# A change to a kernel

A Trainium2 kernel in Tile for eight cores. Each change is traced through the code before it is run; then its result is given, and at the end why.

## The inputs

From the reference program:

~~~python
D_MODEL = 1024
BATCH = 1
SEQ = 512
DEPTH = 1
MIX_WIDTH = 512
RG_BLOCKS = 8
RG_BLOCK = MIX_WIDTH // RG_BLOCKS
RG_C = 8.0
CONV_WIDTH = 4
SB_HEADS = 8
SB_HEAD_DIM = MIX_WIDTH // SB_HEADS
Q_BLOCK = 128
HG_HEADS = 4
HG_KEY_DIM = MIX_WIDTH // HG_HEADS
HG_VAL_DIM = MIX_WIDTH // HG_HEADS
HG_CHUNK = 64
D_FF = 4 * D_MODEL
N_BRANCH = 3
N_NORMS = 4
EPS = 1e-6
LB_FLOOR = 1e-30
IN_WIDTHS = (MIX_WIDTH,) * 8 + (D_MODEL,) * 3
D_IN = 8 * MIX_WIDTH + 3 * D_MODEL
kernel_name = "hybrid_rglru_stickbreak_hgrn2_trunk"
_drawn_inputs = setup_float32
def setup_float32(seed: int = 0) -> dict:
    key = jax.random.key(0)
    ks = jax.random.split(key, 20)
    f32 = jnp.float32
    nrm = lambda k, s: jax.random.normal(k, s, f32)
    x = nrm(ks[0], (BATCH, SEQ, D_MODEL))
    ln_gains = 1.0 + 0.02 * nrm(ks[1], (DEPTH, N_NORMS, D_MODEL))
    w_in = nrm(ks[2], (DEPTH, D_MODEL, D_IN)) * D_MODEL ** -0.5
    conv_w = nrm(ks[3], (DEPTH, CONV_WIDTH, MIX_WIDTH)) * CONV_WIDTH ** -0.5
    conv_b = 0.01 * nrm(ks[4], (DEPTH, MIX_WIDTH))
    rg_w_a = nrm(ks[5], (DEPTH, RG_BLOCKS, RG_BLOCK, RG_BLOCK)) * RG_BLOCK ** -0.5
    rg_b_a = 0.01 * nrm(ks[6], (DEPTH, MIX_WIDTH))
    rg_w_x = nrm(ks[7], (DEPTH, RG_BLOCKS, RG_BLOCK, RG_BLOCK)) * RG_BLOCK ** -0.5
    rg_b_x = 0.01 * nrm(ks[8], (DEPTH, MIX_WIDTH))
    u = jax.random.uniform(ks[9], (DEPTH, MIX_WIDTH), f32, minval=0.9, maxval=0.999)
    p = u ** (1.0 / RG_C)
    rg_lambda = jnp.log(p) - jnp.log1p(-p)
    lb_logits = 0.1 * nrm(ks[10], (DEPTH, MIX_WIDTH))
    hgrn_norm = 1.0 + 0.02 * nrm(ks[11], (DEPTH, HG_VAL_DIM))
    w_branch = nrm(ks[12], (DEPTH, N_BRANCH, MIX_WIDTH, D_MODEL)) * MIX_WIDTH ** -0.5
    w_out = nrm(ks[13], (DEPTH, D_MODEL, D_MODEL)) * D_MODEL ** -0.5
    w_up = nrm(ks[14], (DEPTH, D_MODEL, D_FF)) * D_MODEL ** -0.5
    w_down = nrm(ks[15], (DEPTH, D_FF, D_MODEL)) * D_FF ** -0.5
    return {"x": x, "ln_gains": ln_gains, "w_in": w_in, "conv_w": conv_w, "conv_b": conv_b,
            "rg_w_a": rg_w_a, "rg_b_a": rg_b_a, "rg_w_x": rg_w_x, "rg_b_x": rg_b_x,
            "rg_lambda": rg_lambda, "lb_logits": lb_logits, "hgrn_norm": hgrn_norm,
            "w_branch": w_branch, "w_out": w_out, "w_up": w_up, "w_down": w_down}
def setup_float32(seed=0):
    import zlib
    import numpy as np
    out = dict(_drawn_inputs(seed))
    spreads = {}
    factors = {}
    for name, (base, spread) in spreads.items():
        noise = np.random.default_rng([zlib.crc32(name.encode()), seed]).standard_normal(out[name].shape)
        drawn = base * np.exp(spread * noise) if base else spread * noise
        out[name] = __import__('jax').numpy.asarray(drawn.astype(out[name].dtype))
    for name, factor in factors.items():
        out[name] = (out[name] * factor).astype(out[name].dtype)
    return out
def setup_inputs():
    return {k: jnp.asarray(v).astype(jnp.bfloat16) for k, v in setup_float32(0).items()}
~~~

## The kernel

This version passes the check below. Lines that stand in the diff are not repeated here, as marked.

~~~python
import math
from concourse import mybir
import concourse.bass as bass
from concourse.masks import make_identity
bf = mybir.dt.bfloat16
f32 = mybir.dt.float32
AF = mybir.ActivationFunctionType
ALU = mybir.AluOpType
G8 = [list(range(8))]
ALLC = ("core_a", "core_b", "hbm")
def input_shard_spec():
    return {
        "w_up": (None, None, ALLC),
        "w_down": (None, ALLC, None),
        "conv_w": (None, None, ALLC),
        "conv_b": (None, ALLC),
        "rg_w_a": (None, ALLC, None, None),
        "rg_w_x": (None, ALLC, None, None),
        "rg_b_a": (None, ALLC),
        "rg_b_x": (None, ALLC),
        "rg_lambda": (None, ALLC),
        "hgrn_norm": (None, "hbm"),
    }
def kernel(tc, ins, outs):
    nc = tc.nc
    out = outs[0]
    ds = bass.ds
# ... lines 28 to 122 stand in the diff
            ms = sb.tile([128, 1], f32, name=f"ms{b}")
            V.tensor_scalar(out=ms[:], in0=ssq[:], scalar1=1.0 / 1024, scalar2=1e-6, op0=ALU.mult, op1=ALU.add)
            inv = sb.tile([128, 1], f32, name=f"inv{b}")
            P.tensor_tensor(out=inv[:], in0=ms[:], in1=nhalf[:], op=ALU.pow)
            xs = sb.tile([128, 1024], bf, name="xs", bufs=2)
            V.tensor_scalar(out=xs[:], in0=xb[b][:], scalar1=inv[:], scalar2=None, op0=ALU.mult)
            tp = ps([128, 8, 128], bf)
            for k in range(8):
# ... lines 131 to 141 stand in the diff
                    T.matmul(pst[:, t], win[:, k, c0:c0 + 128], hT[:, k, t], start=(k == 0), stop=(k == 7))
            for k in range(8):
                T.matmul(vps[:, b, :], hT[:, k, t], win[:, k, 256:384], start=(k == 0), stop=(k == 7))
        def proj(c0):
            p_ = ps([128, 512])
# ... lines 147 to 152 stand in the diff
        S.activation(out=kk[:], in_=fps[:], func=AF.Sigmoid, scale=-1.0)
# ... lines 154 to 172 stand in the diff
            Kv = Kr[:].rearrange("p (n two m) -> p n two m", two=2, m=m)
            P.tensor_copy(out=Lv[:, :, 0, :], in_=Kv[:, :, 0, :])
            S.copy(out=Lv[:, :, 1, :], in_=Qv[:, :, 1, :])
            Lt[m] = L
# ... lines 177 to 198 stand in the diff
        V.tensor_copy(out=hgnf[64:128, :], in_=hgn[64:128, :])
        V.scalar_tensor_tensor(out=y[:, 3, :], in0=rgps[64:128, :], scalar=hgnf[64:128, :], in1=sg[64:128, :],
                               op0=ALU.mult, op1=ALU.mult)
        cwf = sb.tile([64, 4], f32, name="cwf")
        P.tensor_copy(out=cwf[:], in_=cw[:])
        dg = sb.tile([64, 4, 128], bf, name="dg")
        for k in range(4):
            for h in range(2):
                P.tensor_scalar(out=dg[:, k, h * 64:(h + 1) * 64], in0=ident[0:64, 0:64], scalar1=cwf[:, k:k + 1],
                                scalar2=None, op0=ALU.mult)
        cbf = sb.tile([128, 1], f32, name="cbf")
# ... lines 210 to 342 stand in the diff
            inc = cc.remote_dma_broadcast_einops(yr[:], y[:].rearrange("p c (s f) -> p c s f", s=8), remote_sem=rcv,
                                                 rearrange="R p c S f -> S p R c f")
            cc.wait_inc(rcv, inc, acquire=[yr[:]])
        yK = sb.tile([128, 4, 4, 64], bf, name="yK")
        yrv = yr[:].rearrange("p (j two) c f -> p j two c f", two=2)
        V.tensor_copy(out=yK[0:64], in_=yrv[:, :, 0])
        V.tensor_copy(out=yK[64:128], in_=yrv[:, :, 1])
        osq = sb.tile([128, 4, 64], bf, name="osq")
        V.tensor_tensor(out=osq[:], in0=yK[:, :, 2, :], in1=yK[:, :, 2, :], op=ALU.mult)
# ... lines 352 to 363 stand in the diff
        tt = sb.tile([128, 8, 64], f32, name="tt", tag="Kr")
        for br in range(3):
            bp = ps([128, 8, 64])
            for c in range(8):
                for j in range(4):
                    rhs = yc[:, j, :] if br == 2 else yK[:, j, br, :]
                    T.matmul(bp[:, c, :], wb[:, br, j, c * 128:(c + 1) * 128], rhs, start=(j == 0), stop=(j == 3))
            gsl = grv[:, br * 8:(br + 1) * 8, :]
            if br == 0:
                V.tensor_tensor(out=mg[:], in0=bp[:], in1=gsl, op=ALU.mult)
            else:
                V.tensor_tensor(out=tt[:], in0=bp[:], in1=gsl, op=ALU.mult)
                V.tensor_tensor(out=(mg if br == 1 else mT)[:], in0=mg[:], in1=tt[:], op=ALU.add)
        op_ = ps([128, 512])
        for c in range(8):
            for h in range(2):
                T.matmul(op_[h * 64:(h + 1) * 64, :], mT[:, c, :], wo[:, c, h * 512:(h + 1) * 512],
                         start=(c == 0), stop=(c == 7))
        def rnorm(src, tag):
            jk = sb.tile([128, 512], bf, name="jk")
            s1 = sb.tile([128, 1], f32, name=f"s1{tag}")
            S.activation(out=jk[:], in_=src, func=AF.Square, accum_out=s1[:])
# ... lines 386 to 393 stand in the diff
        V.scalar_tensor_tensor(out=x1[:], in0=op_[:], scalar=r1[:], in1=gb[:, 0, :], op0=ALU.mult, op1=ALU.mult)
        V.tensor_tensor(out=x1[:], in0=x1[:], in1=xo[:], op=ALU.add)
        r2 = rnorm(x1[:], "b")
        h2 = sb.tile([128, 512], bf, name="h2")
        V.scalar_tensor_tensor(out=h2[:], in0=x1[:], scalar=r2[:], in1=gb[:, 1, :], op0=ALU.mult, op1=ALU.mult)
        tp = ps([128, 4, 2, 64], bf)
        for c in range(4):
            T.transpose(tp[:, c].rearrange("p h f -> p (h f)"), h2[:, c * 128:(c + 1) * 128], ident[:])
        h2T = sb.tile([128, 2, 4, 64], bf, name="h2T")
        V.tensor_copy(out=h2T[:].rearrange("p h c f -> p c h f"), in_=tp[:])
        ha = sb.tile([128, 8, 8, 64], bf, name="ha")
        with tc.collective(replica_groups=G8, shared_outs=[ha[:]], sems=1, stream="a") as cc:
            (rcv,) = cc.sems
            inc = cc.remote_dma_broadcast_einops(ha[:], h2T[:].rearrange("p h c f -> p (h c) f"), remote_sem=rcv,
                                                 repeat="R p k f -> S p R k f")
            cc.wait_inc(rcv, inc, acquire=[ha[:]])
        u = sb.tile([128, 4, 512], bf, name="u")
        for c in range(4):
            up = ps([128, 512])
            for k in range(8):
                T.matmul(up[:].rearrange("p (r f) -> p r f", r=8), wu[:, k, c * 128:(c + 1) * 128], ha[:, :, k, :],
                         start=(k == 0), stop=(k == 7))
            rl = sb.tile([128, 512], bf, name="rl", bufs=2)
            S.activation(out=rl[:], in_=up[:], func=AF.Relu)
            V.tensor_tensor(out=u[:, c, :], in0=rl[:], in1=rl[:], op=ALU.mult)
        dd = sb.tile([128, 8, 512], bf, name="dd", tag="big8")
        for s in range(8):
            dp = ps([128, 512])
            for c in range(4):
                for h in range(2):
                    T.matmul(dp[h * 64:(h + 1) * 64, :], u[:, c, s * 64:(s + 1) * 64], wd[:, c, h * 512:(h + 1) * 512],
                             start=(c == 0), stop=(c == 3))
            if s % 2:
                V.tensor_copy(out=dd[:, s, :], in_=dp[:])
            else:
                S.copy(out=dd[:, s, :], in_=dp[:])
        dr = sb.tile([128, 8, 512], bf, name="dr", tag="big16")
        with tc.collective(replica_groups=G8, shared_outs=[dr[:]], sems=1, stream="a") as cc:
            (rcv,) = cc.sems
            inc = cc.remote_dma_broadcast_einops(dr[:], dd[:], remote_sem=rcv, rearrange="R p S f -> S p R f")
            cc.wait_inc(rcv, inc, acquire=[dr[:]])
        mp = ps([128, 512])
        for r in range(8):
            T.matmul(mp[:], ident[:], dr[:, r, :], start=(r == 0), stop=(r == 7))
        r3 = rnorm(mp[:], "c")
        yo = sb.tile([128, 512], bf, name="yo")
        yt = sb.tile([128, 512], f32, name="yt", tag="sf")
        V.scalar_tensor_tensor(out=yt[:], in0=mp[:], scalar=r3[:], in1=gb[:, 2, :], op0=ALU.mult, op1=ALU.mult)
        V.tensor_tensor(out=yo[:], in0=yt[:], in1=x1[:], op=ALU.add)
        yall = sb.tile([128, 8, 512], bf, name="yall", tag="big24")
        with tc.collective(replica_groups=G8, shared_outs=[yall[:]], sems=1, stream="a") as cc:
            (rcv,) = cc.sems
            inc = cc.remote_dma_broadcast_einops(yall[:], yo[:], remote_sem=rcv, repeat="R p f -> S p R f")
            cc.wait_inc(rcv, inc, acquire=[yall[:]])
        for h in range(2):
            (nc.sync if h == 0 else nc.scalar).dma_start(
                out=out[0].rearrange("(r f) (h c) -> h f r c", r=8, h=2)[h], in_=yall[h * 64:(h + 1) * 64])
~~~

## The check

Each version is built for the chip and then run in the instruction-level simulator with its race detector on. The run must end, and the outputs must be finite and agree with the reference within bounds. A version can fail by a data race, a semaphore race, a deadlock, NaN or inf, wrong values, a read of memory that it has not written, or a refusal by the build. The simulator fills memory that was never written with NaN and refuses most reads of bytes that still belong to an earlier tile. Tile gives a tile its slot at its first write; tiles of one tag take their slots in the order in which the code first writes them, while other ready work may be reordered; a deadlock over slots is found when the kernel is built. The race detector takes semaphore waits and drains, with what follows from them, as order. Queue order serves between TensorE's matmuls and transposes, except in the row-tile case below; on another engine it does not order a compute instruction's write after an earlier compute instruction's read, whatever the distance. It also counts as data races, when nothing orders them, two engines on one PSUM bank and 32-partition quadrant, reads included; two matmuls from different row tiles of one tiling mode into one bank and quadrant; and two Pool instructions in which different Q7 cores both read or both write the same 16 partitions, the cores being counted from each operand's start partition. A wait on an engine's compute instruction covers its earlier compute instructions. Most reads of SBUF or PSUM bytes last written under another tensor's name are refused, padding included.

## Change 1, to the kernel above

~~~diff
--- before.py
+++ after.py
@@ -28,95 +28,91 @@
     V, S, P, T = nc.vector, nc.scalar, nc.gpsimd, nc.tensor
     x = ins["x"][0]
     w_in = ins["w_in"][0]
-    pid = nc.partition_id()
-    with tc.sbuf_pool(name="sb", bufs=1) as sb, tc.psum_pool(name="ps", bufs=8) as pp, \
-            tc.manual_schedule(engines={mybir.EngineType.PE}):
+    with tc.sbuf_pool(name="sb", bufs=1) as sb, tc.psum_pool(name="ps", bufs=6) as pp, \
+            tc.psum_pool(name="acc", bufs=1) as pa, \
+            tc.manual_schedule(engines={mybir.EngineType.PE, mybir.EngineType.Activation}):
         def ps(shape, dt=f32):
             return pp.tile(shape, dt, name="bank")
-        xb = [sb.tile([128, 1024], bf, name=f"x{b}") for b in range(4)]
+        xb = [sb.tile([128, 1024], bf, name=f"xin{b}") for b in range(4)]
+        lam = sb.tile([64, 1], bf, name="lam")
+        with nc.allow_non_contiguous_dma(reason="small per-channel vectors"):
+            nc.scalar.dma_start(out=lam[:], in_=ins["rg_lambda"][0].rearrange("(p o) -> p o", o=1))
+        for b in range(4):
+            nc.sync.dma_start(out=xb[b][:], in_=x[b * 128:(b + 1) * 128, :])
+        pid = nc.partition_id()
         win = sb.tile([128, 8, 1024], bf, name="win", tag="big16")
         head = pid // 2
         def wload(eng, c0, n, off):
             eng.dma_start(out=win[:, :, c0:c0 + n],
                           in_=w_in[:, ds(off, n)].rearrange("(k p) n -> p k n", p=128))
-        for b in range(4):
-            nc.sync.dma_start(out=xb[b][:], in_=x[b * 128:(b + 1) * 128, :])
+        g0 = sb.tile([128, 8], bf, name="g0")
+        cw = sb.tile([64, 4], bf, name="cw")
+        cb = sb.tile([128, 1], bf, name="cb")
+        bax = sb.tile([128, 1], bf, name="bax")
+        hgn = sb.tile([128, 1], bf, name="hgn")
+        wax = sb.tile([64, 128], bf, name="wax")
+        with nc.allow_non_contiguous_dma(reason="small per-channel vectors"):
+            nc.scalar.dma_start(out=g0[:], in_=ins["ln_gains"][0, 0].rearrange("(k p) -> p k", p=128))
         wload(nc.scalar, 0, 128, head * 128 + 2560)
-        wload(nc.scalar, 128, 128, head * 128 + 2048)
+        wload(nc.sync, 128, 128, head * 128 + 2048)
         wload(nc.sync, 256, 64, pid * 64 + 1536)
         wload(nc.sync, 320, 64, pid * 64 + 3072)
         wload(nc.sync, 384, 64, pid * 64 + 512)
         wload(nc.sync, 448, 64, pid * 64 + 1024)
         wload(nc.sync, 512, 64, pid * 64)
         wload(nc.sync, 576, 64, pid * 64 + 3584)
-        wload(nc.sync, 640, 384, pid * 384 + 4096)
-        g0 = sb.tile([128, 8], bf, name="g0")
-        cw = sb.tile([64, 4], bf, name="cw")
-        cb = sb.tile([128, 1], bf, name="cb")
-        bax = sb.tile([128, 1], bf, name="bax")
-        lam = sb.tile([64, 1], bf, name="lam")
-        hgn = sb.tile([128, 1], bf, name="hgn")
-        wax = sb.tile([64, 128], bf, name="wax")
         with nc.allow_non_contiguous_dma(reason="small per-channel vectors"):
-            nc.scalar.dma_start(out=g0[:], in_=ins["ln_gains"][0, 0].rearrange("(k p) -> p k", p=128))
             nc.sync.dma_start(out=cw[:], in_=ins["conv_w"][0].rearrange("k p -> p k"))
             for h in range(2):
                 nc.sync.dma_start(out=cb[h * 64:(h + 1) * 64, :], in_=ins["conv_b"][0].rearrange("(p o) -> p o", o=1))
             nc.sync.dma_start(out=bax[0:64, :], in_=ins["rg_b_a"][0].rearrange("(p o) -> p o", o=1))
             nc.sync.dma_start(out=bax[64:128, :], in_=ins["rg_b_x"][0].rearrange("(p o) -> p o", o=1))
-            nc.sync.dma_start(out=lam[:], in_=ins["rg_lambda"][0].rearrange("(p o) -> p o", o=1))
             nc.sync.dma_start(out=hgn[64:128, :], in_=ins["hgrn_norm"][0].rearrange("(p o) -> p o", o=1))
         nc.sync.dma_start(out=wax[:, 0:64], in_=ins["rg_w_a"][0, 0])
         nc.sync.dma_start(out=wax[:, 64:128], in_=ins["rg_w_x"][0, 0])
+        wload(nc.sync, 640, 384, pid * 384 + 4096)
         wb = sb.tile([128, 3, 4, 1024], bf, name="wb", tag="big24")
         for br in range(3):
             nc.sync.dma_start(out=wb[:, br], in_=ins["w_branch"][0, br].rearrange("(j p) n -> p j n", p=128))
         wo = sb.tile([128, 8, 1024], bf, name="wo")
         nc.sync.dma_start(out=wo[:], in_=ins["w_out"][0].rearrange("(k p) n -> p k n", p=128))
-        wu = sb.tile([128, 8, 512], bf, name="wu")
-        nc.sync.dma_start(out=wu[:], in_=ins["w_up"][0].rearrange("(k p) n -> p k n", p=128))
-        wd = sb.tile([128, 4, 1024], bf, name="wd")
-        nc.sync.dma_start(out=wd[:], in_=ins["w_down"][0].rearrange("(k p) n -> p k n", p=128))
         xo = sb.tile([128, 512], bf, name="xo")
         gb = sb.tile([128, 3, 512], bf, name="gb")
         for h in range(2):
             nc.sync.dma_start(out=xo[h * 64:(h + 1) * 64, :], in_=x[ds(pid * 64, 64), h * 512:(h + 1) * 512])
             nc.sync.dma_start(out=gb[h * 64:(h + 1) * 64],
                               in_=ins["ln_gains"][0, 1:4, h * 512:(h + 1) * 512][None].to_broadcast([64, 3, 512]))
+        wu = sb.tile([128, 8, 512], bf, name="wu")
+        nc.sync.dma_start(out=wu[:], in_=ins["w_up"][0].rearrange("(k p) n -> p k n", p=128))
+        wd = sb.tile([128, 4, 1024], bf, name="wd")
+        nc.sync.dma_start(out=wd[:], in_=ins["w_down"][0].rearrange("(k p) n -> p k n", p=128))
+        zerom = sb.tile([128, 512], bf, name="zerom")
+        V.memset(zerom[:], 0.0)
         ident = sb.tile([128, 128], bf, name="ident")
         make_identity(nc, ident[:])
         nhalf = sb.tile([128, 1], f32, name="nhalf")
         P.memset(nhalf[:], -0.5)
         epst = sb.tile([128, 1], f32, name="epst")
         P.memset(epst[:], 1e-6)
-        onesm = sb.tile([128, 128], bf, name="onesm")
-        P.memset(onesm[:], 1.0)
-        zerom = sb.tile([128, 64], bf, name="zerom")
-        P.memset(zerom[:], 0.0)
-        tri = sb.tile([128, 128], bf, name="tri")
-        P.affine_select(out=tri[:], in_=onesm[:], pattern=[[-1, 128]], compare_op=ALU.is_gt, fill=0.0,
-                        base=0, channel_multiplier=1)
-        pair = sb.tile([128, 128], f32, name="pair")
-        P.memset(pair[:], 0.0)
-        for o in (0, 64, -64):
-            P.affine_select(out=pair[:], in_=pair[:], pattern=[[-1, 128]], compare_op=ALU.not_equal, fill=1.0,
-                            base=o, channel_multiplier=1)
-        masks = sb.tile([128, 8, 128], bf, name="masks")
-        P.tensor_copy(out=masks[:, 0, :], in_=ident[:])
-        P.memset(masks[:, 1:8, :], 0.0)
-        for i in range(7):
-            m = 1 << i
-            v = masks[:, 1 + i, :].rearrange("p (n two m) -> p n two m", two=2, m=m)[:, :, 1, :]
-            o = onesm[:].rearrange("p (n two m) -> p n two m", two=2, m=m)[:, :, 1, :]
-            n = 128 // (2 * m)
-            P.affine_select(out=v, in_=o, pattern=[[-2 * m, n], [0, m]], compare_op=ALU.is_ge, fill=0.0,
-                            base=0, channel_multiplier=1)
-            P.affine_select(out=v, in_=v, pattern=[[2 * m, n], [0, m]], compare_op=ALU.is_gt, fill=0.0,
-                            base=m, channel_multiplier=-1)
+        warm = ps([128, 512])
+        for _ in range(14):
+            T.matmul(warm[:], zerom[:, 0:128], zerom[:], start=True, stop=True)
+        lamf = sb.tile([64, 1], f32, name="lamf")
+        V.tensor_copy(out=lamf[:], in_=lam[:])
+        la = sb.tile([64, 1], f32, name="la")
+        S.activation(out=la[:], in_=lamf[:], func=AF.Abs)
+        S.activation(out=la[:], in_=la[:], func=AF.Exp, scale=-1.0)
+        S.activation(out=la[:], in_=la[:], func=AF.Ln, bias=1.0)
+        dsg = sb.tile([64, 1], f32, name="dsg")
+        S.activation(out=dsg[:], in_=lamf[:], func=AF.Sigmoid)
         g0f = sb.tile([128, 8], f32, name="g0f")
         V.tensor_copy(out=g0f[:], in_=g0[:])
         hT = sb.tile([128, 8, 512], bf, name="hT", tag="big8")
-        for b in range(4):
+        fps = ps([128, 512])
+        qps = ps([128, 512])
+        vi = sb.tile([128, 4, 128], bf, name="vi")
+        vps = ps([128, 4, 128])
+        def norm_block(b):
             junk = sb.tile([128, 1024], bf, name="junk", bufs=2)
             ssq = sb.tile([128, 1], f32, name=f"ssq{b}")
             S.activation(out=junk[:], in_=xb[b][:], func=AF.Square, accum_out=ssq[:])
@@ -131,11 +127,7 @@
                 T.transpose(tp[:, k, :], xs[:, k * 128:(k + 1) * 128], ident[:])
             V.tensor_tensor(out=hT[:, :, b * 128:(b + 1) * 128], in0=tp[:],
                             in1=g0f[:, :, None].to_broadcast([128, 8, 128]), op=ALU.mult)
-        fps = ps([128, 512])
-        qps = ps([128, 512])
-        vi = sb.tile([128, 4, 128], bf, name="vi")
-        vps = ps([128, 4, 128])
-        for b in range(4):
+        def fqv(b):
             t = slice(b * 128, (b + 1) * 128)
             for pst, c0 in ((fps, 0), (qps, 128)):
                 for k in range(8):
@@ -147,6 +139,14 @@
             for k in range(8):
                 T.matmul(p_[:], win[:, k, c0:c0 + 128], hT[:, k, :], start=(k == 0), stop=(k == 7))
             return p_
+        norm_block(0)
+        norm_block(1)
+        fqv(0)
+        norm_block(2)
+        fqv(1)
+        norm_block(3)
+        fqv(2)
+        fqv(3)
         sf = sb.tile([128, 512], f32, name="sf")
         S.activation(out=sf[:], in_=fps[:], func=AF.Sigmoid)
         kk = sb.tile([128, 512], bf, name="kk")
@@ -154,19 +154,38 @@
         sq = sb.tile([128, 512], bf, name="sq")
         S.activation(out=sq[:], in_=qps[:], func=AF.Sigmoid)
         S.copy(out=vi[:], in_=vps[:])
+        E = sb.tile([128, 512], f32, name="E1")
+        V.tensor_scalar(out=E[:], in0=sf[:], scalar1=1e-30, scalar2=None, op0=ALU.add)
         qq = sb.tile([128, 512], bf, name="qq")
         V.tensor_tensor(out=qq[:], in0=qps[:], in1=sq[:], op=ALU.mult)
-        E = sb.tile([128, 512], f32, name="E1")
-        V.tensor_scalar(out=E[:], in0=sf[:], scalar1=1e-30, scalar2=None, op0=ALU.add)
         Qr = sb.tile([128, 512], f32, name="Qr")
         V.tensor_tensor(out=Qr[:], in0=qq[:], in1=E[:], op=ALU.mult)
         Kr = sb.tile([128, 512], f32, name="Kr")
         P.tensor_copy(out=Kr[:], in_=kk[:])
         qkps = proj(384)
         rgps = proj(512)
+        onesm = sb.tile([128, 128], bf, name="onesm")
+        P.memset(onesm[:], 1.0)
+        negm = sb.tile([128, 128], bf, name="negm")
+        P.affine_select(out=negm[:], in_=zerom[:, 0:128], pattern=[[-1, 128]], compare_op=ALU.is_gt, fill=-1e30,
+                        base=0, channel_multiplier=1)
+        masks = sb.tile([128, 6, 128], bf, name="masks")
+        P.tensor_copy(out=masks[:, 0, :], in_=ident[:])
+        P.memset(masks[:, 1:6, :], 0.0)
+        for i in range(5):
+            m = 1 << i
+            v = masks[:, 1 + i, :].rearrange("p (n two m) -> p n two m", two=2, m=m)[:, :, 1, :]
+            o = onesm[:].rearrange("p (n two m) -> p n two m", two=2, m=m)[:, :, 1, :]
+            n = 128 // (2 * m)
+            P.affine_select(out=v, in_=o, pattern=[[-2 * m, n], [0, m]], compare_op=ALU.is_ge, fill=0.0,
+                            base=0, channel_multiplier=1)
+            P.affine_select(out=v, in_=v, pattern=[[2 * m, n], [0, m]], compare_op=ALU.is_gt, fill=0.0,
+                            base=m, channel_multiplier=-1)
+        A3 = sb.tile([128, 4, 128], bf, name="A3")
+        P.memset(A3[:], 0.0)
         Lt = {}
-        m = 1
-        while m <= 256:
+        def level(m):
+            nonlocal E
             L = sb.tile([128, 512], bf, name=f"L{m}")
             Lv = L[:].rearrange("p (n two m) -> p n two m", two=2, m=m)
             Qv = Qr[:].rearrange("p (n two m) -> p n two m", two=2, m=m)
@@ -177,22 +196,24 @@
             if m < 256:
                 n = 512 // (2 * m)
                 Ev = E[:].rearrange("p (n two) -> p n two", two=2)
+                P.tensor_tensor(out=Kv[:, :, 0, :], in0=Kv[:, :, 0, :],
+                                in1=Ev[:, :, 1:2].to_broadcast([128, n, m]), op=ALU.mult)
                 V.tensor_tensor(out=Qv[:, :, 1, :], in0=Qv[:, :, 1, :],
                                 in1=Ev[:, :, 0:1].to_broadcast([128, n, m]), op=ALU.mult)
-                V.tensor_tensor(out=Kv[:, :, 0, :], in0=Kv[:, :, 0, :],
-                                in1=Ev[:, :, 1:2].to_broadcast([128, n, m]), op=ALU.mult)
                 E2 = sb.tile([128, n], f32, name=f"E{2 * m}")
                 V.tensor_tensor(out=E2[:], in0=Ev[:, :, 0], in1=Ev[:, :, 1], op=ALU.mult)
                 E = E2
-            m *= 2
         y = sb.tile([64, 4, 512], bf, name="y")
         gt = sb.tile([128, 3, 512], bf, name="gt")
-        def gate(c):
-            gp = proj(640 + 128 * c)
-            S.activation(out=gt[:, c, :], in_=gp[:], func=AF.Sigmoid)
+        qT = sb.tile([64, 512], bf, name="qT")
+        kT = sb.tile([64, 512], bf, name="kT")
+        S.activation(out=qT[:], in_=qkps[0:64, :], func=AF.Copy, scale=0.125)
+        S.copy(out=kT[:], in_=qkps[64:128, :])
+        level(1)
+        gp0 = proj(640)
         xr = sb.tile([64, 515], bf, name="xr")
         V.memset(xr[:, 0:3], 0.0)
-        V.tensor_copy(out=xr[:, 3:515], in_=rgps[0:64, :])
+        S.copy(out=xr[:, 3:515], in_=rgps[0:64, :])
         sg = sb.tile([128, 512], bf, name="sg")
         S.activation(out=sg[64:128, :], in_=rgps[64:128, :], func=AF.Sigmoid)
         hgnf = sb.tile([128, 1], f32, name="hgnf")
@@ -210,133 +231,155 @@
         P.tensor_copy(out=cbf[:], in_=cb[:])
         baxf = sb.tile([128, 1], f32, name="baxf")
         P.tensor_copy(out=baxf[:], in_=bax[:])
-        lamf = sb.tile([64, 1], f32, name="lamf")
-        P.tensor_copy(out=lamf[:], in_=lam[:])
-        la = sb.tile([64, 1], f32, name="la")
-        S.activation(out=la[:], in_=lamf[:], func=AF.Abs)
-        S.activation(out=la[:], in_=la[:], func=AF.Exp, scale=-1.0)
-        S.activation(out=la[:], in_=la[:], func=AF.Ln, bias=1.0)
         lm = sb.tile([64, 1], f32, name="lm")
         P.tensor_scalar(out=lm[:], in0=lamf[:], scalar1=-1.0, scalar2=0.0, op0=ALU.mult, op1=ALU.max)
         P.tensor_tensor(out=lm[:], in0=lm[:], in1=la[:], op=ALU.add)
-        cneg = sb.tile([64, 1], f32, name="cneg")
-        P.tensor_scalar(out=cneg[:], in0=lm[:], scalar1=-8.0, scalar2=None, op0=ALU.mult)
-        gate(0)
+        chalf = sb.tile([64, 1], f32, name="chalf")
+        P.tensor_scalar(out=chalf[:], in0=lm[:], scalar1=-4.0, scalar2=None, op0=ALU.mult)
+        chunks = [(512, [(3, 0)]), (512, [(2, 0), (0, 384)]), (256, [(1, 0)])]
+        wts = {}
+        def attn_z(ci):
+            w, parts = chunks[ci]
+            zp = ps([128, w])
+            for tb, off in parts:
+                n = 128 * (tb + 1)
+                T.matmul(zp[:, off:off + n], qT[:, tb * 128:(tb + 1) * 128], kT[:, 0:n], start=True, stop=True,
+                         skip_group_check=True)
+                T.matmul(zp[:, off + n - 128:off + n], ident[:], negm[:], start=False, stop=True,
+                         skip_group_check=True)
+            keep = sb.tile([128, w], f32, name=f"keep{ci}", tag=f"keep{ci}")
+            S.activation(out=keep[:], in_=zp[:], func=AF.Sigmoid, scale=-1.0)
+            sz = sb.tile([128, w], bf, name=f"sz{ci}")
+            S.activation(out=sz[:], in_=zp[:], func=AF.Sigmoid)
+            for tb, off in parts:
+                n = 128 * (tb + 1)
+                pr = sb.tile([128, n + 1], bf, name=f"pr{tb}")
+                P.memset(pr[:, n:n + 1], 1.0)
+                kv = keep[:, off:off + n][:, ::-1]
+                V.tensor_tensor_scan(out=pr[:, 0:n][:, ::-1], data0=kv, data1=kv, initial=1.0,
+                                     op0=ALU.mult, op1=ALU.min)
+                wt = sb.tile([128, n], bf, name=f"wt{tb}")
+                V.tensor_tensor(out=wt[:], in0=sz[:, off:off + n], in1=pr[:, 1:n + 1], op=ALU.mult)
+                wts[tb] = wt
+        attn_z(0)
+        S.activation(out=gt[:, 0, :], in_=gp0[:], func=AF.Sigmoid)
+        level(2)
         cps = ps([128, 512])
         for k in range(4):
             T.matmul(cps[:], dg[:, k, :], xr[:, k:k + 512], start=(k == 0), stop=(k == 3))
         xc = sb.tile([128, 512], bf, name="xc")
         S.activation(out=xc[:], in_=cps[:], func=AF.Identity, bias=cbf[:])
-        qT = sb.tile([64, 512], bf, name="qT")
-        kT = sb.tile([64, 512], bf, name="kT")
-        V.tensor_scalar(out=qT[:], in0=qkps[0:64, :], scalar1=0.125, scalar2=None, op0=ALU.mult)
-        S.copy(out=kT[:], in_=qkps[64:128, :])
-        chunks = [(512, [(0, 0)]), (512, [(1, 0), (3, 384)]), (256, [(2, 0)])]
-        where = {0: (0, 0), 1: (1, 0), 3: (1, 384), 2: (2, 0)}
-        zps, sps, lsg = [], [], []
-        for ci, (w, parts) in enumerate(chunks):
-            zp = ps([128, w])
-            for sbk, off in parts:
-                T.matmul(zp[:, off:off + 512 - 128 * sbk], kT[:, sbk * 128:(sbk + 1) * 128], qT[:, sbk * 128:512],
-                         start=True, stop=True)
-            zps.append(zp)
-            az = sb.tile([128, w], f32, name=f"az{ci}")
-            S.activation(out=az[:], in_=zp[:], func=AF.Abs)
-            S.activation(out=az[:], in_=az[:], func=AF.Exp, scale=-1.0)
-            S.activation(out=az[:], in_=az[:], func=AF.Ln, bias=1.0)
-            sp = sb.tile([128, w], bf, name=f"sp{ci}")
-            V.scalar_tensor_tensor(out=sp[:], in0=zp[:], scalar=0.0, in1=az[:], op0=ALU.max, op1=ALU.add)
-            for sbk, off in parts:
-                P.affine_select(out=sp[:, off:off + 128], in_=sp[:, off:off + 128], pattern=[[1, 128]],
-                                compare_op=ALU.is_gt, fill=0.0, base=0, channel_multiplier=-1)
-            sps.append(sp)
-            V.scalar_tensor_tensor(out=az[:], in0=zp[:], scalar=0.0, in1=az[:], op0=ALU.min, op1=ALU.subtract)
-            lsg.append(az)
-        gate(1)
+        attn_z(1)
+        gp1 = proj(768)
         rps = ps([128, 512])
         T.matmul(rps[:], wax[:], xc[0:64, :], start=True, stop=True)
-        ri = sb.tile([128, 512], f32, name="ri")
+        level(4)
+        ri = sb.tile([128, 512], f32, name="ri", tag="sf")
         S.activation(out=ri[:], in_=rps[:], func=AF.Sigmoid, bias=baxf[:])
         th = sb.tile([64, 512], f32, name="th")
-        S.activation(out=th[:], in_=ri[0:64, :], func=AF.Tanh, scale=cneg[:])
+        S.activation(out=th[:], in_=ri[0:64, :], func=AF.Tanh, scale=chalf[:])
+        attn_z(2)
+        nth = sb.tile([64, 512], f32, name="nth")
+        V.tensor_scalar(out=nth[:], in0=th[:], scalar1=-1.0, scalar2=0.0, op0=ALU.mult, op1=ALU.max)
+        rec = sb.tile([64, 512], f32, name="rec", tag="E1")
+        V.tensor_scalar(out=rec[:], in0=nth[:], scalar1=1.0, scalar2=None, op0=ALU.add)
+        V.reciprocal(out=rec[:], in_=rec[:])
+        a = sb.tile([64, 512], f32, name="a")
+        V.scalar_tensor_tensor(out=a[:], in0=th[:], scalar=1.0, in1=rec[:], op0=ALU.add, op1=ALU.mult)
         ix = sb.tile([64, 512], f32, name="ix")
-        V.tensor_tensor(out=ix[:], in0=ri[64:128, :], in1=xc[64:128, :], op=ALU.mult)
-        gate(2)
+        P.tensor_tensor(out=ix[:], in0=ri[64:128, :], in1=xc[64:128, :], op=ALU.mult)
+        ixr = sb.tile([64, 512], f32, name="ixr")
+        P.tensor_tensor(out=ixr[:], in0=ix[:], in1=rec[:], op=ALU.mult)
+        level(8)
+        S.activation(out=gt[:, 1, :], in_=gp1[:], func=AF.Sigmoid)
+        level(16)
+        ops = pa.tile([64, 512], f32, name="ops")
+        T.matmul(ops[:], zerom[:, 0:64], zerom[:], start=True, stop=True, skip_group_check=True)
+        def av(A, col, sblk, tblk):
+            T.matmul(ops[:, tblk * 128:(tblk + 1) * 128], vi[:, sblk, 64:128], A[:, col:col + 128],
+                     start=False, stop=True, skip_group_check=True)
+        def scores(lt, rt):
+            sc = ps([128, 4, 128])
+            for b in range(4):
+                t = slice(b * 128, (b + 1) * 128)
+                T.matmul(sc[:, b, :], lt[:, t], rt[:, t], start=True, stop=True)
+            return sc
+        def masked(i, sc):
+            A = sb.tile([128, 512], bf, name="A", bufs=4)
+            V.tensor_tensor(out=A[:].rearrange("p (b t) -> p b t", b=4), in0=sc[:],
+                            in1=masks[:, i:i + 1, :].to_broadcast([128, 4, 128]), op=ALU.mult)
+            return A
+        def av4(A):
+            for b in range(4):
+                av(A, b * 128, b, b)
+        A0 = masked(0, scores(kk, qq))
+        A1 = masked(1, scores(Lt[1], Lt[1]))
+        gp2 = proj(896)
+        S.activation(out=gt[:, 2, :], in_=gp2[:], func=AF.Sigmoid)
+        av4(A0)
+        av4(A1)
+        A0 = masked(2, scores(Lt[2], Lt[2]))
+        A1 = masked(3, scores(Lt[4], Lt[4]))
+        level(32)
+        level(64)
+        av4(A0)
+        av4(A1)
+        wT = sb.tile([128, 10, 128], bf, name="wT")
+        order = [(3, s) for s in range(4)] + [(2, s) for s in range(3)] + [(0, 0)] + [(1, s) for s in range(2)]
+        where = {p: i for i, p in enumerate(order)}
+        for lo, hi in ((0, 8), (8, 10)):
+            wtp = ps([128, hi - lo, 128], bf)
+            for i in range(lo, hi):
+                tb, s_ = order[i]
+                T.transpose(wtp[:, i - lo, :], wts[tb][:, s_ * 128:(s_ + 1) * 128], ident[:])
+            S.copy(out=wT[:, lo:hi, :], in_=wtp[:])
+        sqn = sb.tile([64, 512], f32, name="sqn", tag="keep0")
+        S.activation(out=sqn[:], in_=nth[:], func=AF.Sqrt)
+        mu = sb.tile([64, 512], f32, name="mu", tag="keep1")
+        V.scalar_tensor_tensor(out=mu[:], in0=sqn[:], scalar=2.0, in1=ixr[:], op0=ALU.mult, op1=ALU.mult)
+        V.tensor_copy(out=mu[:, 0:1], in_=ix[:, 0:1])
+        V.tensor_tensor_scan(out=y[:, 0, :], data0=a[:], data1=mu[:], initial=0.0, op0=ALU.mult, op1=ALU.add)
+        A0 = masked(4, scores(Lt[8], Lt[8]))
+        A1 = masked(5, scores(Lt[16], Lt[16]))
+        level(128)
+        level(256)
+        ybp = pa.tile([64, 512], f32, name="ybp")
+        for tb in range(4):
+            for s_ in range(tb + 1):
+                T.matmul(ybp[:, tb * 128:(tb + 1) * 128], vi[:, s_, 0:64], wT[:, where[(tb, s_)], :],
+                         start=(s_ == 0), stop=(s_ == tb))
+        S.copy(out=y[:, 1, :], in_=ybp[:])
+        av4(A0)
+        av4(A1)
+        sc = scores(Lt[32], Lt[32])
+        S.copy(out=A3[0:32, :, 32:64], in_=sc[0:32, :, 32:64])
+        S.copy(out=A3[64:96, :, 96:128], in_=sc[64:96, :, 96:128])
+        sc = scores(Lt[64], Lt[64])
+        S.copy(out=A3[0:64, :, 64:128], in_=sc[0:64, :, 64:128])
+        sc = ps([128, 2, 128])
+        for j in range(2):
+            T.matmul(sc[:, j, :], Lt[128][:, 2 * j * 128:(2 * j + 1) * 128],
+                     Lt[128][:, (2 * j + 1) * 128:(2 * j + 2) * 128], start=True, stop=True)
+        A0 = sb.tile([128, 512], bf, name="A", bufs=4)
+        S.copy(out=A0[:, 0:256], in_=sc[:].rearrange("p b t -> p (b t)"))
+        sc = ps([128, 2, 256])
+        for j in range(2):
+            T.matmul(sc[:, j, :], Lt[256][:, j * 128:(j + 1) * 128], Lt[256][:, 256:512], start=True, stop=True)
+        A1 = sb.tile([128, 512], bf, name="A", bufs=4)
+        V.tensor_copy(out=A1[:], in_=sc[:].rearrange("p b t -> p (b t)"))
+        av4(A3[:].rearrange("p b t -> p (b t)"))
+        av(A0, 0, 0, 1)
+        av(A0, 128, 2, 3)
+        for j in range(2):
+            for tb in range(2):
+                av(A1, j * 256 + tb * 128, j, 2 + tb)
+        V.tensor_copy(out=y[:, 2, :], in_=ops[:])
         gr = sb.tile([128, 8, 3, 64], bf, name="gr")
         with tc.collective(replica_groups=G8, shared_outs=[gr[:]], sems=1, stream="a") as cc:
             (rcv,) = cc.sems
             inc = cc.remote_dma_broadcast_einops(gr[:], gt[:].rearrange("p c (s f) -> p c s f", s=8), remote_sem=rcv,
                                                  rearrange="R p c S f -> S p R c f")
             cc.wait_inc(rcv, inc, acquire=[gr[:]])
-        a = sb.tile([64, 512], f32, name="a")
-        S.activation(out=a[:], in_=ri[0:64, :], func=AF.Exp, scale=cneg[:])
-        a2 = sb.tile([64, 512], f32, name="a2")
-        V.tensor_tensor(out=a2[:], in0=a[:], in1=a[:], op=ALU.mult)
-        V.scalar_tensor_tensor(out=a2[:], in0=a2[:], scalar=1.0, in1=th[:], op0=ALU.add, op1=ALU.mult)
-        V.tensor_scalar(out=a2[:], in0=a2[:], scalar1=-1.0, scalar2=2.0 ** -64, op0=ALU.mult, op1=ALU.max)
-        S.activation(out=a2[:], in_=a2[:], func=AF.Ln)
-        mu = sb.tile([64, 512], f32, name="mu")
-        S.activation(out=mu[:], in_=a2[:], func=AF.Exp, scale=0.5)
-        V.memset(mu[:, 0:1], 1.0)
-        V.tensor_tensor(out=mu[:], in0=mu[:], in1=ix[:], op=ALU.mult)
-        V.tensor_tensor_scan(out=y[:, 0, :], data0=a[:], data1=mu[:], initial=0.0, op0=ALU.mult, op1=ALU.add)
-        wts = []
-        for ci, (w, parts) in enumerate(chunks):
-            Sp = ps([128, w])
-            for sbk, off in parts:
-                wid = 512 - 128 * sbk
-                later = [j for j in range(sbk + 1, 4)]
-                T.matmul(Sp[:, off:off + wid], tri[:], sps[ci][:, off:off + wid], start=True, stop=True, skip_group_check=True)
-                for j in later:
-                    cj, oj = where[j]
-                    T.matmul(Sp[:, off + (j - sbk) * 128:off + wid], onesm[:], sps[cj][:, oj:oj + 512 - 128 * j],
-                             start=False, stop=True, skip_group_check=True)
-            V.tensor_tensor(out=lsg[ci][:], in0=lsg[ci][:], in1=Sp[:], op=ALU.subtract)
-            wt = sb.tile([128, w], bf, name=f"wt{ci}")
-            S.activation(out=wt[:], in_=lsg[ci][:], func=AF.Exp)
-            for sbk, off in parts:
-                P.affine_select(out=wt[:, off:off + 128], in_=wt[:, off:off + 128], pattern=[[1, 128]],
-                                compare_op=ALU.is_gt, fill=0.0, base=0, channel_multiplier=-1)
-            wts.append(wt)
-        ybp = ps([64, 512])
-        for sbk in range(4):
-            ci, off = where[sbk]
-            T.matmul(ybp[:, sbk * 128:512], vi[:, sbk, 0:64], wts[ci][:, off:off + 512 - 128 * sbk],
-                     start=(sbk == 0), stop=True, skip_group_check=True)
-        V.tensor_copy(out=y[:, 1, :], in_=ybp[:])
-        ops = ps([64, 512])
-        T.matmul(ops[:], zerom[:], hT[:, 0, :], start=True, stop=True, skip_group_check=True)
-        def av(A, col, sblk, tblk, last=False):
-            T.matmul(ops[:, tblk * 128:(tblk + 1) * 128], vi[:, sblk, 64:128], A[:, col:col + 128],
-                     start=False, stop=True, skip_group_check=True)
-        for i in range(8):
-            sc = ps([128, 4, 128])
-            lt, rt = (kk, qq) if i == 0 else (Lt[1 << (i - 1)],) * 2
-            for b in range(4):
-                t = slice(b * 128, (b + 1) * 128)
-                T.matmul(sc[:, b, :], lt[:, t], rt[:, t], start=True, stop=True)
-            A = sb.tile([128, 512], bf, name="A", bufs=4)
-            V.tensor_tensor(out=A[:].rearrange("p (b t) -> p b t", b=4), in0=sc[:],
-                            in1=masks[:, i:i + 1, :].to_broadcast([128, 4, 128]), op=ALU.mult)
-            for b in range(4):
-                av(A, b * 128, b, b)
-        sc = ps([128, 2, 128])
-        for j in range(2):
-            T.matmul(sc[:, j, :], Lt[128][:, 2 * j * 128:(2 * j + 1) * 128],
-                     Lt[128][:, (2 * j + 1) * 128:(2 * j + 2) * 128], start=True, stop=True)
-        A = sb.tile([128, 512], bf, name="A", bufs=4)
-        S.copy(out=A[:, 0:256], in_=sc[:].rearrange("p b t -> p (b t)"))
-        av(A, 0, 0, 1)
-        av(A, 128, 2, 3)
-        sc = ps([128, 2, 256])
-        for j in range(2):
-            T.matmul(sc[:, j, :], Lt[256][:, j * 128:(j + 1) * 128], Lt[256][:, 256:512], start=True, stop=True)
-        A = sb.tile([128, 512], bf, name="A", bufs=4)
-        S.copy(out=A[:], in_=sc[:].rearrange("p b t -> p (b t)"))
-        for j in range(2):
-            for tb in range(2):
-                av(A, j * 256 + tb * 128, j, 2 + tb, last=(j == 1))
-        V.tensor_copy(out=y[:, 2, :], in_=ops[:])
         yr = sb.tile([64, 8, 4, 64], bf, name="yr")
         with tc.collective(replica_groups=G8, shared_outs=[yr[:]], sems=1, stream="a") as cc:
             (rcv,) = cc.sems
@@ -352,12 +395,17 @@
         nps = ps([128, 256])
         T.matmul(nps[:], onesm[:], osq[:].rearrange("p j f -> p (j f)"), start=True, stop=True)
         rin = sb.tile([128, 256], f32, name="rin")
-        S.activation(out=rin[:], in_=nps[:], func=AF.Ln, scale=1.0 / 128, bias=epst[:])
-        S.activation(out=rin[:], in_=rin[:], func=AF.Exp, scale=-0.5)
+        S.activation(out=rin[:], in_=nps[:], func=AF.Sqrt, scale=1.0 / 128, bias=epst[:])
+        V.reciprocal(out=rin[:], in_=rin[:])
         og = sb.tile([128, 4, 64], f32, name="og")
         V.tensor_tensor(out=og[:], in0=yK[:, :, 2, :], in1=yK[:, :, 3, :], op=ALU.mult)
         yc = sb.tile([128, 4, 64], bf, name="yc")
         V.tensor_tensor(out=yc[:], in0=og[:], in1=rin[:].rearrange("p (j f) -> p j f", j=4), op=ALU.mult)
+        pair = sb.tile([128, 128], f32, name="pair")
+        P.memset(pair[:], 0.0)
+        for o in (0, 64, -64):
+            P.affine_select(out=pair[:], in_=pair[:], pattern=[[-1, 128]], compare_op=ALU.not_equal, fill=1.0,
+                            base=o, channel_multiplier=1)
         grv = gr[:].rearrange("p r c f -> p (r c) f")
         mg = sb.tile([128, 8, 64], f32, name="mg", tag="Qr")
         mT = sb.tile([128, 8, 64], bf, name="mT")
@@ -386,8 +434,8 @@
             p1 = ps([128, 1])
             T.matmul(p1[:], pair[:], s1[:], start=True, stop=True)
             r = sb.tile([128, 1], f32, name=f"r{tag}")
-            S.activation(out=r[:], in_=p1[:], func=AF.Ln, scale=1.0 / 1024, bias=epst[:])
-            S.activation(out=r[:], in_=r[:], func=AF.Exp, scale=-0.5)
+            S.activation(out=r[:], in_=p1[:], func=AF.Sqrt, scale=1.0 / 1024, bias=epst[:])
+            V.reciprocal(out=r[:], in_=r[:])
             return r
         r1 = rnorm(op_[:], "a")
         x1 = sb.tile([128, 512], f32, name="x1")
~~~

### Trace

1. The diff, in its order.
 - Pools: `ps` goes from 8 to 6 banks, pool `acc` is added, and Activation is manually scheduled along with PE.
 - Loads are reordered, and `x{b}` becomes `xin{b}`.
 - `zerom` widens to 512 on Vector. `warm` matmuls, early `la` and `dsg` are added.
 - `norm_block`/`fqv` are interleaved.
 - `onesm`, `negm`, the six `masks` and `A3` move or are new. `level(m)` becomes a function, with its Kr multiply on Pool.
 - Attention becomes sigmoid, reversed scan and transposes (`keep`, `sz`, `pr`, `wt`, `wT`).
 - The RG-LRU algebra changes (`chalf`, `nth`, `rec`, `ixr`), and `ix` moves to Pool.
 - The `ops` work is spread out, and levels 32/64 go through `A3`.
 - Ln/Exp norms become Sqrt and `reciprocal`; `pair` moves.

2. PSUM count. `bank` has 6 slots; `ops` and `ybp` have one each, so 8 banks. The first writes run warm, tp0, tp1, fps, qps, vps, tp2, tp3, qkps, rgps, gp0, zp0, cps, zp1, gp1, rps, zp2. Can ordered PE and ordered ACT block each other? tp2 takes warm's slot and tp3 takes tp0's. qkps to zp0 follow releases of tp and of fps/qps/vps, whose ACT readers (`sf`, `kk`, `sq`, `vi`) need only fqv(3). gp0 is freed by `gt[:, 0, :]`, which follows `attn_z(0)` on ACT, and zp0 precedes cps on PE. Later, sc0, sc1 and gp2 need three slots. No cycle appears.

3. The `A` tag has 4 slots and 8 tiles. Tile 5 (`masked(4)`) needs the first `av4(A0)`, which PE issues before `scores(Lt[8], Lt[8])`. Tile 7 (`S.copy(out=A0[:, 0:256]`) needs tile 3, whose av4 precedes the transposes. This closes.

4. Accumulation bits. `ops` is seeded by a start=True matmul of `zerom` over all 512 columns, so later start=False matmuls add. `ybp` uses `start=(s_ == 0)` per tb; each start clears the bank's bits, but earlier groups are already complete. In chunk 1, tb=2 issues both of its matmuls before tb=0 starts at column 384. The Trainium skill's PSUM page says a start clears bits and not data, so the finished sums stay.

5. Attention values. Row t, column s. `negm` keeps 0 where p-j>0 and puts -1e30 elsewhere, so the masked keep is 1 and the masked sz is 0. The reversed scan gives pr[j] = product of keep[k] for k>=j; `op1=ALU.min` with keep changes nothing, since the state never exceeds 1. `pr[:, n:n+1]` is 1.0 by Pool memset, and wt[s]=sz[s]*pr[s+1]. For tb=3, n=512; for tb=0, off=384 and n=128. `wT` index: (3,0) is 0, (0,0) is 7, (1,1) is 9, with 8+2 split over wtp. An 8x128 bf16 tile is 2048 bytes, one bank. Right values.

6. RG-LRU. th=tanh(log_a/2), rec=1/(1-th), a=(1+th)rec. 1-a^2=4·nth·rec^2, so mu=2·sqrt(nth)·rec·ix, and column 0 is replaced by ix. This matches the earlier algebra.

7. Levels. m=1: E has 512 values, n=256; m=16: n=16; m=256 makes no further E. `nonlocal E` carries the chain, and calls run 1 to 256 in order. `A3` receives [0:32, 32:64], [64:96, 96:128] and [0:64, 64:128], which are disjoint and over zeros; level 32 and level 64 pairs are exactly these. Closed.

8. Reused tags. `rec` in E1 is first written after level(1), the last E1 reader; `ri` is in sf after E's read; `sqn` and `mu` are in keep0/keep1 after their scans. Each is written under its own name before it is read.

9. SBUF bytes per partition. Through the weights, xo and gb 86016; constants 4096; junk, xs, hT 16384; gates to Kr 12288; L and E 11296; A3 to dg 13344; attention 12928; RG 11264; A and wT 6656; gr to mT 13312; x1 to yo 20480. Sum 208064. Small tiles at 32 bytes add about 1152, giving 209216 against 212992. It fits.

10. Moved operand: `P.tensor_tensor(out=ix[:], in0=ri[64:128, :], in1=xc[64:128, :], op=ALU.mult)`. This was on Vector. Operands are SBUF, so the engine can reach them. Which cores read what? The check counts cores from each operand's start partition, so cores 0-3 read partitions 64-127 and write 0-63.

11. Which Pool instructions read 64-127 with other cores nearby? `level(4)` issues `P.tensor_copy(out=Lv[:, :, 0, :], in_=Kv[:, :, 0, :])` and then `P.tensor_tensor(out=Kv[:, :, 0, :], in0=Kv[:, :, 0, :], ...)`, both on 128 partitions from 0, so cores 4-7 read 64-127. Between that multiply and `ix` stand only the `pr1` memset, which waits on nothing covering it, and the waits of `ix` itself on ACT (`ri`, `xc`).

12. Does ACT's `ri` carry Pool's level(4) multiply with it? Its inputs are rps and `baxf`; its slot comes from sf. ACT's earlier L4 copy reads Qr, written by Vector. `th` needs `chalf`, an older Pool result. None of these follows level(4)'s Pool multiply. The L4 copy may be covered by the multiply's own write-after-read wait, but the multiply is not covered. The Trainium skill's GPSIMD page states that consecutive Pool instructions are no barrier between Q7 cores, so queue order gives nothing here.

13. After `ix`: `ixr` reads `ix`, so Pool waits on it, and level(8)'s Pool work following `ixr` is ordered. If the scheduler moves level(8) ahead of `ixr`, the wait of `ixr` does not order that pair. On either arrangement some full-width Pool read beside `ix` lacks a wait.

14. Remaining places: Sqrt with `reciprocal` gives the same rsqrt; `pair` is written before rnorm; `onesm` is written before `nps`. These close.

15. Weighing: values, slots, space and banks hold. The one fault met is the Pool `ix` with its start at 64 against level(4)'s 128-partition multiply, two instructions whose different Q7 cores read the same 16-partition groups with no wait seen between. The forecast is a data race; doubt remains over whether a wait unseen here separates them.

Verdict before the run: it fails with a data race (chance of passing: 40 in 100).

### Result

The version passed the check.

## Why change 1 passed

A near version was refused by the build:

~~~text
ValueError: Not enough space for pool "sb" with 210.3125 kb per partition, max_allocated=0 in MemoryType.SB. There was 207.8740234375 kb per partition left
Pool allocated at kernel.py:38
~~~

From that version to this one:

~~~diff
--- before.py
+++ after.py
@@ -34,5 +34,5 @@
         def ps(shape, dt=f32):
             return pp.tile(shape, dt, name="bank")
-        xb = [sb.tile([128, 1024], bf, name=f"x{b}") for b in range(4)]
+        xb = [sb.tile([128, 1024], bf, name=f"xin{b}") for b in range(4)]
         lam = sb.tile([64, 1], bf, name="lam")
         with nc.allow_non_contiguous_dma(reason="small per-channel vectors"):
@@ -248,5 +248,5 @@
                 T.matmul(zp[:, off + n - 128:off + n], ident[:], negm[:], start=False, stop=True,
                          skip_group_check=True)
-            keep = sb.tile([128, w], f32, name=f"keep{ci}")
+            keep = sb.tile([128, w], f32, name=f"keep{ci}", tag=f"keep{ci}")
             S.activation(out=keep[:], in_=zp[:], func=AF.Sigmoid, scale=-1.0)
             sz = sb.tile([128, w], bf, name=f"sz{ci}")
@@ -275,5 +275,5 @@
         T.matmul(rps[:], wax[:], xc[0:64, :], start=True, stop=True)
         level(4)
-        ri = sb.tile([128, 512], f32, name="ri")
+        ri = sb.tile([128, 512], f32, name="ri", tag="sf")
         S.activation(out=ri[:], in_=rps[:], func=AF.Sigmoid, bias=baxf[:])
         th = sb.tile([64, 512], f32, name="th")
@@ -282,5 +282,5 @@
         nth = sb.tile([64, 512], f32, name="nth")
         V.tensor_scalar(out=nth[:], in0=th[:], scalar1=-1.0, scalar2=0.0, op0=ALU.mult, op1=ALU.max)
-        rec = sb.tile([64, 512], f32, name="rec")
+        rec = sb.tile([64, 512], f32, name="rec", tag="E1")
         V.tensor_scalar(out=rec[:], in0=nth[:], scalar1=1.0, scalar2=None, op0=ALU.add)
         V.reciprocal(out=rec[:], in_=rec[:])
@@ -334,7 +334,7 @@
                 T.transpose(wtp[:, i - lo, :], wts[tb][:, s_ * 128:(s_ + 1) * 128], ident[:])
             S.copy(out=wT[:, lo:hi, :], in_=wtp[:])
-        sqn = sb.tile([64, 512], f32, name="sqn")
+        sqn = sb.tile([64, 512], f32, name="sqn", tag="keep0")
         S.activation(out=sqn[:], in_=nth[:], func=AF.Sqrt)
-        mu = sb.tile([64, 512], f32, name="mu")
+        mu = sb.tile([64, 512], f32, name="mu", tag="keep1")
         V.scalar_tensor_tensor(out=mu[:], in0=sqn[:], scalar=2.0, in1=ixr[:], op0=ALU.mult, op1=ALU.mult)
         V.tensor_copy(out=mu[:, 0:1], in_=ix[:, 0:1])
~~~

The place where the near version broke is SBUF. The near version's pool "sb" asked for 210.3125 kb per partition with 207.8740234375 kb left, 2.4384765625 kb too much. The differing lines put four 2 KiB tiles into slots whose tiles are finished: `ri` with `tag="sf"`, `rec` with `tag="E1"`, `sqn` with `tag="keep0"`, `mu` with `tag="keep1"`. That saves 8 KiB. The rename to `xin{b}` gives 2 KiB back, since the old name `x1` would share its tag with the later `x1` tile. The result is 204.3125 kb, or 209216 bytes, with 3.5615234375 kb to spare. `tag=f"keep{ci}"` repeats the default tag and changes no size.

The deciding rule is from the message and the code: tiles of one tag share `bufs` slots, here one, and the pool must fit. The reuse is sound because the last readers of `sf` (the `E1` add), of `E1` (`level(1)`), and of `keep0` and `keep1` (the scans) all precede the new writers in the code, and each new tile is written before it is read.

The Pool `ix` does read partitions 64 to 127 from cores counted from 64, beside full-width Pool work. The run reports no race there; which wait or Pool order separates them is not shown. A simulator pass settles nothing about the chip.

The trace in hindsight. Steps 11 to 13 went wrong in what they concluded. Steps 11 and 12 took the text order around `P.tensor_tensor(out=ix[:], in0=ri[64:128, :], in1=xc[64:128, :], op=ALU.mult)` as Pool's issue order, and step 13 then weighed only one other order, `level(8)` ahead of `ixr`, before it claimed an unwaited pair "on either arrangement". The printed `tc.manual_schedule(engines={mybir.EngineType.PE, mybir.EngineType.Activation})` leaves Pool out, so Pool's neighbours of `ix` are the scheduler's choice; but whatever their order, those steps did not show that no wait separates the pair. The concern over cores counted from 64 was a fair one, and step 15 kept a doubt; what was unfounded is step 13's flat claim.

Step 9's sum, 209216 bytes, matches the message after the tag changes. Its limit of 212992 is 129 bytes too high: 207.8740234375 kb is 212863 bytes. Step 8 checked the reused tags and closed them rightly, but did not visit the `x1` tag that `xin{b}` separates.

To carry over. When a change shares slots by tag to fit SBUF, add up the bytes and check that each old tile's last reader precedes the new writer. For a Pool operand starting at 64, first check whether a wait or an explicit drain separates it from a neighbour before calling the neighbour unordered.
